# A change to a kernel

A Trainium2 kernel in raw Bass. Each change is traced through the code before it is run; then its result is given, and at the end why.

## The inputs

From the reference program:

~~~python
D_MODEL = 1024
BATCH = 1
SEQ = 512
DEPTH = 1
CHUNK = 64
Q_BLOCK = 128
A_HEADS = 8
A_HEAD_DIM = 64
A_WIDTH = A_HEADS * A_HEAD_DIM
B_HEADS = 8
B_Q_RANK = 256
B_KV_RANK = 128
B_NOPE = 64
B_ROPE = 32
B_V_DIM = 64
B_WIDTH = B_HEADS * B_V_DIM
ROPE_BASE = 10000.0
FFN_HIDDEN = 2816
NORM_EPS = 1e-6
NEG_INF = -1e30
IN_SIZES = (A_WIDTH, A_WIDTH, A_WIDTH, A_HEADS, B_Q_RANK, B_KV_RANK, B_ROPE, D_MODEL, D_MODEL)
IN_WIDTH = 3 * A_WIDTH + A_HEADS + B_Q_RANK + B_KV_RANK + B_ROPE + 2 * D_MODEL
NSA_HEADS = 16
NSA_KV_GROUPS = 2
NSA_HEADS_PER_GROUP = NSA_HEADS // NSA_KV_GROUPS
NSA_HEAD_DIM = 64
CMP_BLOCK = 32
CMP_STRIDE = 16
CMP_HIDDEN = 256
SLC_BLOCK = 64
SLC_TOPN = 16
WINDOW = 512
ROPE_THETA = 500000.0
ROPE_DIM = NSA_HEAD_DIM // 4
FORCED_SCORE = 1.0e4
RET_HEADS = 8
RET_KEY_DIM = 64
RET_VAL_DIM = 128
RET_CHUNK = 128
RET_ROPE_THETA = 10000.0
D_FF = 2816
EPS = 1e-6
GN_EPS = 1e-5
NEG_INF_2 = -1e30
NSA_Q_W = NSA_HEADS * NSA_HEAD_DIM
D_IN = sum(IN_WIDTHS)
def setup_inputs(seed=0):
    out = dict(first_inputs(seed))
    for name, value in second_inputs(seed + 1).items():
        if name != "x":
            out[name + "_2"] = value
    return out
def setup_inputs(seed=0):
    import zlib
    import numpy as np
    out = dict(_drawn_inputs(seed))
    spreads = {}
    factors = {'q_a_norm_g': 8.0,
     'kv_a_norm_g': 6.924,
     'b_gate': 8.0,
     'ffn1_norm_2': 5.867,
     'mix_norm_2': 4.389,
     'cmp_pos_emb_2': 52.201,
     'ret_gn_gain_2': 23.613,
     'ffn2_norm_2': 20.52,
     'final_norm_2': 22.416}
    for name, (base, spread) in spreads.items():
        noise = np.random.default_rng([zlib.crc32(name.encode()), seed]).standard_normal(out[name].shape)
        drawn = base * np.exp(spread * noise) if base else spread * noise
        out[name] = __import__('jax').numpy.asarray(drawn.astype(out[name].dtype))
    for name, factor in factors.items():
        out[name] = (out[name] * factor).astype(out[name].dtype)
    return out
~~~

## The kernel

This version passes the check below. Parts that the changes do not touch are left out, as marked.

~~~python
from contextlib import ExitStack
import numpy as np
import concourse.bass as bass
from concourse import mybir
P = 128
D = 1024
S = 512
KT = D // P
TB = S // P
FF = 2816
FT = FF // P
RING = 4
LOOKAHEAD = 2
CW = KT * P
# ... lines 15 to 43 left out
COLS = {}
# ... lines 45 to 52 left out
def build_program(nc, stream, xt, cols, tables, rows, decays, pos, w2, out):
    top = ExitStack()
    with top:
        origin = -(-nc.sbuf_base // 32) * 32
        top.enter_context(nc.sbuf_tensor("arena", [P, (nc.sbuf_top - nc.sbuf_base) // 4 - 16], F32))
        def sb(name, shape, dt, at):
            assert origin + at + 4 * int(np.prod(shape[1:])) <= nc.sbuf_usable_end, name
            return nc.alloc_sbuf_tensor_at(name, shape, dt, offset=origin + at)
        def sem(name):
            return top.enter_context(nc.semaphore(name))
        K = 1024
        T2 = 2 * K
        w_raw = sb("w_raw", [P, 2, CW], F32, 0)
        w_hi = sb("w_hi", [P, RING, CW], F32R, 8 * K)
        w_lo = sb("w_lo", [P, RING, CW], F32R, 24 * K)
        x = sb("x", [P, KT, S], F32, 40 * K)
        xn_hi = sb("xn_hi", [P, KT, S], F32R, 56 * K)
        xn_lo = sb("xn_lo", [P, KT, S], F32R, 72 * K)
        ident = sb("ident", [P, P], F32, 88 * K)
        ones = sb("ones", [P, P], F32, 88 * K + 512)
        col = sb("col", [P, P], F32, 89 * K)
# ... lines 74 to 76 left out
        norm_r = sb("norm_r", [P, S], F32, 96 * K)
        small = sb("small", [P, 128], F32, 98 * K)
        w2_sb = sb("w2_sb", [P, 4, P], F32, 99 * K)
        A0 = 101 * K
        N0 = 199 * K
# ... lines 82 to 91 stand in the diff
        split_lo = sem("w_split_lo")
        used = sem("chunks_used")
        consts_in = sem("consts_in")
        consts_made = sem("consts_made")
        x_in, col_in = [sem(f"x_in{n}") for n in range(4)], sem("col_in")
        passed = sem("passed")
        stored = sem("stored")
        def place(first, j, i=0, n=0):
# ... lines 100 to 105 left out
        def low_part(dve, ring, slot):
# ... lines 107 to 109 left out
        def ahead(part, eng, first, j, i=0, n=0):
            if n or first + j + LOOKAHEAD < CHUNKS:
                part(eng, *place(first, j + LOOKAHEAD, i, n))
        def apart(eng):
            eng.sem_inc(passed, 1)
        def finished(eng, first, j, i=0, n=0):
            ring, slot = place(first, j, i, n)
            eng.wait_ge(used, RING * ring + (slot + 1 + RING))
        def ready(pe, first, j, i=0, n=0):
            ring, slot = place(first, j, i, n)
            pe.wait_ge(split_lo, RING * ring + (slot + 1))
            return slot
        def mm3(to, a_hi, a_lo, b_hi, b_lo, start=True, stop=True):
            nc.tensor.matmul(to, a_hi, b_hi, start=start, stop=False, skip_group_check=True)
            nc.tensor.matmul(to, a_hi, b_lo, start=False, stop=False, skip_group_check=True)
            return nc.tensor.matmul(to, a_lo, b_hi, start=False, stop=stop, skip_group_check=True)
        def mm2(to, both, first, second, start=True, stop=True):
            nc.tensor.matmul(to, both, first, start=start, stop=False, skip_group_check=True)
            return nc.tensor.matmul(to, both, second, start=False, stop=stop, skip_group_check=True)
        def tile_chunk(slot, to, b_hi, b_lo, at=0, tiles=KT, normed=None):
            order = normed[1] if normed else list(range(tiles))
            for n, k in enumerate(order):
                if normed:
                    nc.tensor.wait_ge(normed[0][0], normed[0][1] - len(order) + n + 1)
                last = mm3(to, w_hi[:, slot, (at + k) * P:(at + k + 1) * P], w_lo[:, slot, (at + k) * P:(at + k + 1) * P],
                           b_hi[:, k, :], b_lo[:, k, :], n == 0, n == tiles - 1)
            return last
        norm_sems = {k: sem(f"norm_{k}") for k in ("squared", "summed", "root", "recip", "scaled", "hi", "lo", "low", "added")}
        norms = dict.fromkeys(norm_sems, 0)
        def count_up(**added):
            before = dict(norms)
            for k, n in added.items():
                norms[k] += n
            return before
# ... lines 144 to 168 left out
        def joint_gains(dve):
# ... lines 170 to 174 left out
            nc.vector.tensor_scalar(weights, weights, EPS, None, ALU.add).then_inc(gains_made, 1)
        def joint_root(act):
            act.wait_ge(gains_made, 3)
            weights = col[:, COLS["weights"]:COLS["weights"] + KT]
            nc.scalar.activation(weights, weights, ACT.Sqrt).then_inc(gains_made, 1)
        ffn_sems = {k: sem(f"ffn_{k}") for k in ("scaled", "silu", "product", "hi", "lo", "x", "done")}
# ... lines 181 to 189 stand in the diff
            nb = count_up(squared=KT, summed=1, root=1, recip=1, hi=KT, low=KT, added=KT - 1)
            first_one, b = ffns[0] == 0, FT * ffns[0]
# ... lines 192 to 199 stand in the diff
            def pe_part(pe):
                slots = []
                for j in range(2):
                    slots.append(ready(pe, first_in, j))
                    if j == 0:
                        pe.wait_ge(s["product"], b + 1)
                        pe.wait_ge(m["hi"], nb["hi"] + banks_free)
# ... lines 207 to 223 left out
                for k in range(KT):
                    if k == KT // 2:
                        pe.wait_ge(m["added"], nb["added"] + KT - 1)
                        nc.tensor.matmul(banks[7][:], ones[:], total_sq, start=True, stop=True,
                                         skip_group_check=True).then_inc(m["summed"], 1)
                    w = slice(k * P, (k + 1) * P)
                    last = mm3(banks[3][:], w_hi[:, slot, w], w_lo[:, slot, w], xn_hi[:, k, :], xn_lo[:, k, :], k == 0,
                               k == KT - 1)
                last.then_inc(used, 1)
                for j in range(4):
                    slot = ready(pe, first_in, 4 + j)
# ... lines 235 to 246 stand in the diff
                    for o in (range(KT) if stop else (4, 5, 6, 0, 1, 2, 3, 7)):
                        if start and o in (0, 2):
                            pe.wait_ge(s["product"], b + FT + 1 + o // 2)
# ... lines 250 to 257 stand in the diff
                if joint:
                    pe.wait_ge(f["added"], KT)
                    nc.tensor.matmul(banks[7][:], ones[:], fin_r[:], start=True, stop=True).then_inc(f["summed"], 1)
                for j in range(4):
                    down(j, j, j == 0, False)
                with pe.Fori(0, FT // 4 - 1) as i:
                    for j in range(4):
                        down(j + 4, i * 4 + (j + 4), False, False, i, N_DOWN)
                if not lb:
                    for j in range(FT // 4 * 4, FT):
                        down(j, j, False, j == FT - 1)
                    return
                slots = {}
                for j in (FT - 2, FT - 1):
                    pe.wait_ge(s["lo"], j + (b + 3))
                    slots[j] = ready(pe, first_down, j)
# ... lines 274 to 282 stand in the diff
                        end.then_inc(s["done"], 1)
                if closing:
                    last_sum(pe)
            def last_sum(pe):
                pe.wait_ge(s["x"], x_before + (3 if opened else 1))
                pe.wait_ge(m["added"], lb["added"] + KT - 3)
                nc.tensor.matmul(last_bank[:], ones[:], total_sq, start=True, stop=False, skip_group_check=True)
                for k in (KT - 2, KT - 1):
                    pe.wait_ge(m["squared"], lb["squared"] + k + 1)
                    end = nc.tensor.matmul(last_bank[:], ones[:], squares[:, k % 4, :], start=False, stop=k == KT - 1,
                                           skip_group_check=True)
                end.then_inc(m["summed"], 1)
            def act_part(act):
                if joint:
                    act.wait_ge(gains_made, 4)
                for k in range(KT):
                    act.wait_ge(source_done[0], source_done[1] + k)
                    nc.scalar.activation(xn_hi[:, k, :], x[:, k, :], ACT.Identity,
                                         scale=col[:, gain + k:gain + k + 1]).then_inc(m["hi"], 1)
                ahead(high_part, act, first_in, 0)
                for k in range(KT):
                    if k == 2:
                        ahead(high_part, act, first_in, 1)
                    if k >= 4:
                        act.wait_ge(m["added"], nb["added"] + max(k - 4, 1))
                    weight = COLS["weights"] + k
                    nc.scalar.activation(squares[:, k % 4, :], x[:, k, :], ACT.Square,
                                         scale=col[:, weight:weight + 1] if joint else 1.0).then_inc(m["squared"], 1)
                ahead(high_part, act, first_in, 2)
                ahead(high_part, act, first_in, 3)
                act.wait_ge(m["summed"], nb["summed"] + 1)
# ... lines 314 to 341 stand in the diff
                    nc.scalar.activation(small[:, 0:1], eps, ACT.Sqrt)
                    for k in range(KT):
                        act.wait_ge(s["x"], x_before + k + 1)
                        if k >= 4:
                            act.wait_ge(m["added"], lb["added"] + max(k - 4, 1))
                        nc.scalar.activation(squares[:, k % 4, :], x[:, k, :], ACT.Square).then_inc(m["squared"], 1)
                        if opened:
                            nc.scalar.activation(xg_hi[:, k, :], x[:, k, :], ACT.Identity,
                                                 scale=col[:, opened + k:opened + k + 1]).then_inc(m["hi"], 1)
# ... lines 351 to 354 left out
            def stream_down(eng, part):
                with eng.Fori(0, FT // 4) as i:
                    for j in range(4):
                        ahead(part, eng, first_down, j, i, N_DOWN)
# ... lines 359 to 361 left out
            def dve_part(dve):
                if first_one:
                    dve.sem_inc(s["product"], 2)
                for k in range(KT):
                    dve.wait_ge(m["hi"], nb["hi"] + k + 1)
                    nc.vector.scalar_tensor_tensor(xn_lo[:, k, :], x[:, k, :], col[:, gain + k:gain + k + 1],
                                                   xn_hi[:, k, :], ALU.mult, ALU.subtract).then_inc(m["low"], 1)
                for j in range(4):
                    ahead(low_part, dve, first_in, j)
# ... lines 371 to 401 stand in the diff
                    nc.vector.reciprocal(fin_r[:], fin_r[:]).then_inc(f["root"], 1)
                    dve.wait_ge(f["root"], 2)
                    for k in range(KT):
                        at = joint + k
                        nc.vector.scalar_tensor_tensor(x[:, k, :], x[:, k, :], col[:, at:at + 1], fin_r[:], ALU.mult,
                                                       ALU.mult).then_inc(f["scaled"], 1)
# ... lines 408 to 438 left out
            def pool_part(pool):
                if first_one:
                    pool.sem_inc(s["lo"], 2)
                pool.wait_ge(m["low"], nb["low"] + KT)
                for k in range(1, KT):
                    pool.wait_ge(m["squared"], nb["squared"] + k + 1)
                    if k > 1:
# ... lines 446 to 471 stand in the diff
        def link(eng, s):
            count = [0]
            def step(instruction):
                instruction.then_inc(s, 1)
                count[0] += 1
                eng.wait_ge(s, count[0])
# ... lines 478 to 534 left out
        def attention(q_raw, k_raw, v_raw, y_tile, scale, latent, fg):
# ... lines 536 to 623 left out
                nc.scalar.activation(y1[r, h // 2 + y_tile, :], banks[6 + h % 2][other, :], ACT.Copy).then_inc(s["half"], 1)
            def joined(dve, h):
                dve.wait_ge(s["half"], h + 1 + z["half"])
                r, to = halves(h % 2)[0], h // 2 + y_tile
                apart(dve)
                nc.vector.tensor_tensor(y1[r, to, :], y1[r, to, :], banks[6 + h % 2][r, :], ALU.add).then_inc(s["out"], 1)
            def units_act(act, between):
                def highs(h, blocks):
                    for kb in blocks:
                        act.wait_ge(s["turned"], 4 * h + kb + 1 + z["turned"])
                        at_least(act, s["summed"], 4 * (h - 1) + kb + 1, z["summed"])
                        nc.scalar.activation(pt_hi[:, KOFF[kb]:KOFF[kb + 1]], banks[4 + kb % 2][:, 0:S - kb * P],
                                             ACT.Copy).then_inc(s["hi"], 1)
# ... lines 637 to 669 left out
            def scaled(dve, h):
# ... lines 671 to 677 left out
                    nc.vector.tensor_scalar(at, at, inverse[:, n:n + 1], None, ALU.mult).then_inc(s["scaled"], 1)
# ... lines 679 to 705 left out
            return (z, score, units_pe, stage, stage_low, stage_v, stage_v_low, exps, units_act, biased, scaled, units_dve,
                    units_pool)
        r_token = small[:, 64:68]
        def mixer1():
            s, m, a = att_sems, norm_sems, {k: sem(f"b1_{k}") for k in (
# ... lines 711 to 717 stand in the diff
             a_pool) = attention(qk_raw, qk_raw[:, 4:8, :], v_raw, 0, 0.125, False, fga)
            (bz, b_score, b_pe, b_stage, b_stage_low, b_stage_v, b_stage_v_low, b_exps, b_act, b_biased, b_scaled, b_dve,
             b_pool) = attention(mq, mk, mv, 4, 96.0 ** -0.5, True, fgb)
            rotated = slice(64, P)
            done_a = dict(atts)
# ... lines 723 to 1061 left out
            def pool_part(pool):
# ... lines 1063 to 1103 left out
                def lows_of_y(pool, k):
                    pool.wait_ge(merge_sems["y_hi"], k + 1)
                    nc.gpsimd.tensor_tensor(y1_lo[:, k, :], y1[:, k, :], y1_hi[:, k, :], ALU.subtract
                                            ).then_inc(merge_sems["y_lo"], 1)
                b_pool(pool, between_b)
                lows_of_y(pool, 7)
            ROPE_PARTS = 17
            return act_part, pe_part, dve_part, pool_part
# ... lines 1112 to 1117 stand in the diff
            pool.dma_start(m1_first[:, T], g1_d[2 * T:2 * T + 2].rearrange("g p s -> p g s")).then_inc(gates_in[T], 16)
        def more_gates_to(pool, T):
            t = T // 2 % 2
            pool.wait_ge(gates_in[1 - t], 32 if T == 6 else 16)
            pool.dma_start(m1_more[:, T - 2:T], g1_d[2 * T:2 * T + 4].rearrange("(t g) p s -> p t g s", g=2)
                           ).then_inc(gates_in[1 - t], 16)
        def merged_out(pe, s, c0, fo, m_hi, m_lo, first_gated=0):
            slots = [ready(pe, fo, j) for j in range(2)]
# ... lines 1126 to 1141 left out
        def merge_one():
            s, c0 = merge_sems, dict(merges)
# ... lines 1144 to 1148 left out
            def pe_part(pe):
                pe.wait_ge(att_sems["biased"], atts["biased"])
                def half(T, slot, g):
# ... lines 1152 to 1157 left out
                slots = []
# ... lines 1159 to 1168 left out
                        pe.wait_ge(att_sems["lo"], atts["lo"])
# ... lines 1170 to 1196 left out
                dve.sem_inc(s["gated"], 4)
# ... lines 1198 to 1211 left out
                pool.sem_inc(s["lo"], 2)
# ... lines 1213 to 1218 left out
                    nc.gpsimd.tensor_tensor(m1_temp(T, 0), m1_temp(T, 0), m1_temp(T, 1), ALU.add).then_inc(s["sum"], 1)
                    pool.wait_ge(s["hi"], T + 1 + c0["hi"])
                    nc.gpsimd.tensor_tensor(m1_lo[:, T, :], m1_temp(T, 0), m1_hi[:, T, :], ALU.subtract).then_inc(s["lo"], 1)
# ... lines 1222 to 1291 left out
        a_hi = sb("a_hi", [P, KT, S], F32R, A0 + 32 * K)
        a_lo = sb("a_lo", [P, KT, S], F32R, A0 + 16 * K)
# ... lines 1294 to 1324 left out
                            pe.wait_ge(norm_sems["hi"], opened["hi"] + k + 1)
# ... lines 1326 to 1513 left out
                        nc.vector.tensor_copy(pre[:, kv, :], banks[4 + kv][:, 0:256]).then_inc(t["hid"], 1)
# ... lines 1515 to 1790 left out
                def highs(U, blocks):
                    for kb in blocks:
                        act.wait_ge(s["turned"], 4 * U + kb + 1 + z["turned"])
                        if U:
                            act.wait_ge(s["summed"], summed_by(U - 1) - 3 + kb + z["summed"])
                        nc.scalar.activation(npt_hi[:, KOFF[kb]:KOFF[kb + 1]],
                                             banks[4 + kb % 2][:, 0:S - kb * P], ACT.Copy).then_inc(s["hi"], 1)
# ... lines 1798 to 1907 left out
                    nc.vector.tensor_scalar(at, at, inverse[:, n:n + 1], None, ALU.mult).then_inc(s["scaled"], 1)
# ... lines 1909 to 1922 left out
                def joined(i, j):
                    dve.wait_ge(s["half"], 2 * i + j + 1 + z["half"])
                    r = halves(j)[0]
                    apart(dve)
                    nc.vector.tensor_tensor(a_raw[r, i, :], a_raw[r, i, :], banks[6][r, :], ALU.add).then_inc(s["out"], 1)
# ... lines 1928 to 2086 left out
                def highs(h):
                    for n, kb in enumerate(ORDER_K):
                        act.wait_ge(s["weighted"], 4 * h + n + 1)
                        at_least(act, s["summed"], 4 * (h - 1) + n + 1)
                        nc.scalar.activation(ws_hi[:, KOFF[kb]:KOFF[kb + 1]], weighted[:, KOFF[kb]:KOFF[kb + 1]],
                                             ACT.Copy).then_inc(s["hi"], 1)
# ... lines 2093 to 2206 left out
        def pair_by_parts(pe, first, to, b_hi, b_lo, high, low):
            slots = []
# ... lines 2209 to 2218 left out
            for j in range(2):
                for k in range(KT):
                    if j == 0:
                        pe.wait_ge(low[0], low[1] + k + 1)
                    last = nc.tensor.matmul(to[j][:], w_hi[:, slots[j], k * P:(k + 1) * P], b_lo[:, k, :], start=False,
                                            stop=k == KT - 1, skip_group_check=True)
                last.then_inc(used, 1)
        def merge_two(ret, r_low):
            s, c0 = merge_sems, dict(merges)
# ... lines 2228 to 2233 stand in the diff
            def tile_of(n):
                return 2 * (n // 4) + n % 2, n // 2 % 2
            def summands(T):
                return 4 * (T // 2) + 3 + T % 2 + 4 + c0["gated"]
            def pe_part(pe):
                for branch, (y_hi, y_lo) in enumerate(((a_hi, a_lo), (r_hi, r_lo))):
# ... lines 2240 to 2250 left out
                merged_out(pe, s, c0, fo, m2_hi, m2_lo, 12)
            def act_part(act):
                def high_of_sum(T):
                    act.wait_ge(s["sum"], T + 1 + c0["sum"])
                    nc.scalar.activation(m2_hi[:, T, :], m2_temps[:, T, 0, :], ACT.Copy).then_inc(s["hi"], 1)
                for n in range(N):
# ... lines 2257 to 2263 stand in the diff
                        high_of_sum(T - 1)
                    if n % 4 == 0 and n:
# ... lines 2266 to 2271 left out
            def dve_part(dve):
                dve.sem_inc(s["gated"], 4)
# ... lines 2274 to 2283 left out
                for j in range(KT):
                    ahead(low_part, dve, fo, j)
                    finished(dve, fo, j)
                    nc.vector.tensor_tensor(x[:, j, :], x[:, j, :], banks[j % 4][:], ALU.add).then_inc(s["x"], 1)
            def pool_part(pool):
                pool.sem_inc(s["lo"], 2)
                pool.wait_ge(gm_saved, 16 * KT)
                pool.wait_ge(ga_saved, 16 * KT)
# ... lines 2292 to 2298 stand in the diff
                for T in (0, 2):
                    second_gates_to(T)
                for T in range(KT):
                    if T in (1, 3):
                        second_gates_to(T + 3)
                    pool.wait_ge(s["gated"], summands(T))
# ... lines 2305 to 2315 left out
        second, retained = mixer2(scaled_parts(COLS["mix2"]), f1[4], *f1[5:])
# ... lines 2317 to 2320 left out
        block = top.enter_context(nc.Block())
# ... lines 2322 to 2381 left out
    at = np.cumsum([0, 512, 512, 512, 8, 256, 128, 32, D, D])
# ... lines 2383 to 2395 left out
def pack_cols(a):
# ... lines 2397 to 2405 left out
    half = np.float32(10000.0) ** (-np.arange(16, dtype=np.float32) / 16)
# ... lines 2407 to 2415 left out
    row, at = np.arange(P)[:, None], np.arange(S)[None, :]
# ... lines 2417 to 2422 left out
def pack_second(a):
    w = a["w_in_2"][0]
    at = np.cumsum([0, D, P, P, P, P, P, P, 48, S, S, D, D, D, D])
    (q, kc, vc, ks, vs, kw, vw, g, rq, rk, rv, rg, ga, gr) = (w[:, i:j] for i, j in zip(at[:-1], at[1:]))
    order = np.concatenate([np.arange(0, 16), np.arange(32, 48), np.arange(16, 32), np.arange(48, 64)])
    order = (64 * np.arange(8)[:, None] + order).reshape(-1)
# ... lines 2429 to 2481 left out
~~~

## The check

Each version is built for the chip and then run in the instruction-level simulator with its race detector on. The run must end, and the outputs must be finite and agree with the reference within bounds. A version can fail by a data race, a semaphore race, a deadlock, NaN or inf, wrong values, a read of memory that it has not written, or a refusal by the build. The simulator fills memory that was never written with NaN and refuses most reads of bytes that still belong to an earlier tile.

## Change 1, to the kernel above

~~~diff
--- before.py
+++ after.py
@@ -82,10 +82,21 @@
         cumul_raw = sb("cumul_raw", [P, S], F32, 195 * K)
         sq = sb("sq", [P, 2, S], F32, N0)
         squares = sb("squares", [P, 4, S], F32, N0)
-        h_hi = sb("h_hi", [P, FT * S], F32R, A0)
-        h_lo = sb("h_lo", [P, FT * S], F32R, A0 + 44 * K)
-        silu = sb("silu", [P, 2, S], F32, A0 + 88 * K)
-        hid = sb("hid", [P, 2, S], F32, A0 + 92 * K)
+        H = S // 2
+        HT = KT // 2
+        h = sb("h", [P, FT * S], F32, A0)
+        scaled_x = sb("scaled_x", [P, KT, S], F32, A0 + 12 * K)
+        t_raw = sb("t_raw", [P, 4, HT, H], F32, A0 + 28 * K)
+        t_hi = sb("t_hi", [P, 4, HT, H], F32R, A0 + 44 * K)
+        t_lo = sb("t_lo", [P, 4, HT, H], F32R, A0 + 60 * K)
+        down_hi = sb("down_hi", [P, 4, S], F32R, A0 + 60 * K)
+        down_lo = sb("down_lo", [P, 4, S], F32R, A0 + 68 * K)
+        s_hi = sb("s_hi", [P, 4, HT * P], F32R, A0 + 76 * K)
+        s_lo = sb("s_lo", [P, 4, HT * P], F32R, A0 + 84 * K)
+        hid = sb("hid", [P, S], F32, A0 + 92 * K)
+        snaps = sb("snaps", [P, 4, H], F32, A0 + 92 * K)
+        s_raw = sb("s_raw", [P, 2, 2, HT * P], F32, N0)
+        silu = [sb(f"silu{n}", [P, S], F32, at * K) for n, at in enumerate((90, 94))]
         banks = [top.enter_context(nc.psum_tensor(f"bank{b}", [P, S], F32)) for b in range(8)]
         loaded = [sem("w_loaded0"), sem("w_loaded1")]
         split_hi = sem("w_split_hi")
@@ -181,9 +192,15 @@
         fin_sems = {k: sem(f"fin_{k}") for k in ("square", "added", "summed", "root", "scaled")}
         fin_out = sem("fin_out")
         fin_r = sb("fin_r", [P, S], F32, A0 + 96 * K)
+        joint_sq = sb("joint_sq", [P, S], F32, A0 + 42 * K)
         xg_hi = sb("xg_hi", [P, KT, S], F32R, A0 + 16 * K)
         xg_lo = sb("xg_lo", [P, KT, S], F32R, A0 + 44 * K)
         ffns = [0]
+        FIRST_BODY = 2
+        BODIES = FT // 2 - FIRST_BODY
+        C1, C3, C2, C4 = range(4)
+        S2, S1, S3, S4 = range(4)
+        S_AT = ((0, 0), (1, 1), (1, 0), (0, 1))
         def feed_forward(name, factor, gain, source_done, banks_free, joint=None, closing=None, opened=None):
             first_in, first_down = FIRST[f"{name}_in"], FIRST[f"{name}_down"]
             s, m, f = ffn_sems, norm_sems, fin_sems
@@ -192,8 +209,31 @@
             x_before, done_before = KT * ffns[0], (KT - 1) * ffns[0]
             ffns[0] += 1
             N_IN, N_DOWN = 4, 4
+            c, c0 = merge_sems, dict(merges)
+            for k, n in (("sum", 4), ("hi", 4), ("lo", 4), ("gate", KT), ("gated", 0)):
+                merges[k] += n + 4 * BODIES
+            pb = count_up(scaled=5 * BODIES)["scaled"]
+            gates_loaded = list(gates_n)
+            for g in range(2):
+                gates_n[g] += 16 * BODIES
+            def summed(i, n=4):
+                return 4 * i + (c0["sum"] - 4 + n)
+            def part_made(k, i, n):
+                return 4 * i + (c0[k] - 4 + n)
+            def snapped(i, n):
+                return 4 * i + (c0["gate"] + n)
+            def combined(i, n):
+                return 4 * i + (c0["gated"] - 8 + n)
+            def multiplied(i, n):
+                return 5 * i + (pb - 10 + n)
+            def h_tile(i, t, half=None):
+                if half is None:
+                    return h[:, bass.ds(i * 2 * S + t * S, S)]
+                return h[:, bass.ds(i * 2 * S + t * S + half * H, H)]
+            def s_of(n):
+                return s_raw[:, S_AT[n][0], S_AT[n][1], :]
             SECOND = (4, 5, 2, 3)
-            total_sq = hid[:, 0, :]
+            total_sq = hid[:]
             lb = count_up(squared=KT, added=KT - 3, summed=1, root=1, recip=1) if closing or opened else None
             ob = count_up(hi=KT, low=KT) if opened else None
             last_bank = banks[2] if opened else banks[0]
@@ -235,12 +275,44 @@
                     if j == 2:
                         pe.wait_ge(s["product"], b + 4)
                     tile_chunk(slot, banks[SECOND[j]][:], xn_hi, xn_lo).then_inc(used, 1)
-                with pe.Fori(2, FT // 2) as i:
-                    for j in range(4):
-                        slot = ready(pe, first_in, j, i, N_IN)
-                        if j % 2 == 0:
-                            pe.wait_ge(s["product"], 2 * i + (b + j // 2 + 1))
-                        tile_chunk(slot, banks[j][:], xn_hi, xn_lo).then_inc(used, 1)
+                def block(to, a_hi, a_lo, b_hi, b_lo, start=True, stop=True):
+                    for k in range(HT):
+                        w = slice(k * P, (k + 1) * P)
+                        last = mm3(to, a_hi[:, w], a_lo[:, w], b_hi[:, k, :], b_lo[:, k, :], start and k == 0,
+                                   stop and k == HT - 1)
+                    return last
+                lower, upper, left, right = slice(0, HT), slice(HT, KT), slice(0, H), slice(H, S)
+                a1, a2 = slice(0, HT * P), slice(HT * P, KT * P)
+                to_x, to_y, to_z, to_w = (banks[n][:, 0:H] for n in (0, 1, 4, 5))
+                pe.wait_ge(c["lo"], c0["lo"] + 4)
+                with pe.Fori(FIRST_BODY, FT // 2) as i:
+                    gate = ready(pe, first_in, 0, i, N_IN)
+                    pe.wait_ge(s["product"], 2 * i + (b + 1))
+                    block(to_x, w_hi[:, gate, a1], w_lo[:, gate, a1], xn_hi[:, lower, left], xn_lo[:, lower, left],
+                          stop=False).then_inc(m["scaled"], 1)
+                    block(to_y, w_hi[:, gate, a2], w_lo[:, gate, a2], xn_hi[:, upper, left], xn_lo[:, upper, left]
+                          ).then_inc(used, 1)
+                    up = ready(pe, first_in, 1, i, N_IN)
+                    block(to_w, w_hi[:, up, a2], w_lo[:, up, a2], t_hi[:, C4], t_lo[:, C4]).then_inc(used, 1)
+                    plain = ready(pe, first_in, 2, i, N_IN)
+                    pe.wait_ge(s["product"], 2 * i + (b + 2))
+                    block(banks[2][:], w_hi[:, plain, a1], w_lo[:, plain, a1], xn_hi[:, lower, :], xn_lo[:, lower, :],
+                          stop=False)
+                    pe.wait_ge(c["lo"], part_made("lo", i, 1))
+                    pe.wait_ge(c["gate"], snapped(i, 1))
+                    block(to_x, s_hi[:, S2], s_lo[:, S2], t_hi[:, C2], t_lo[:, C2], False, False).then_inc(m["scaled"], 1)
+                    pe.wait_ge(c["lo"], part_made("lo", i, 2))
+                    block(to_z, s_hi[:, S1], s_lo[:, S1], t_hi[:, C1], t_lo[:, C1], stop=False).then_inc(m["scaled"], 1)
+                    block(banks[2][:], w_hi[:, plain, a2], w_lo[:, plain, a2], xn_hi[:, upper, :], xn_lo[:, upper, :],
+                          False).then_inc(used, 1)
+                    pe.wait_ge(c["lo"], part_made("lo", i, 4))
+                    pe.wait_ge(c["gate"], snapped(i, 3))
+                    block(to_x, s_hi[:, S3], s_lo[:, S3], t_hi[:, C3], t_lo[:, C3], False).then_inc(m["scaled"], 1)
+                    pe.wait_ge(c["gate"], snapped(i, 4))
+                    block(to_z, s_hi[:, S4], s_lo[:, S4], xn_hi[:, upper, right], xn_lo[:, upper, right], False
+                          ).then_inc(m["scaled"], 1)
+                    slot = ready(pe, first_in, 3, i, N_IN)
+                    tile_chunk(slot, banks[3][:], xn_hi, xn_lo).then_inc(used, 1)
                 def down(j, k, start, stop, i=0, n=0):
                     pe.wait_ge(s["lo"], k + (b + 3))
                     slot = ready(pe, first_down, j, i, n)
@@ -250,8 +322,8 @@
                         if joint and start and o == 7:
                             pe.wait_ge(f["root"], 1)
                         w = slice(o * P, (o + 1) * P)
-                        last = mm3(banks[o][:], w_hi[:, slot, w], w_lo[:, slot, w], h_hi[:, bass.ds(k * S, S)],
-                                   h_lo[:, bass.ds(k * S, S)], start, stop)
+                        last = mm3(banks[o][:], w_hi[:, slot, w], w_lo[:, slot, w], down_hi[:, j % 4, :],
+                                   down_lo[:, j % 4, :], start, stop)
                         if stop and o < KT - 1:
                             last.then_inc(s["done"], 1)
                     last.then_inc(used, 1)
@@ -274,9 +346,8 @@
                 for o in range(KT):
                     w = slice(o * P, (o + 1) * P)
                     for j in (FT - 2, FT - 1):
-                        at = slice(j * S, (j + 1) * S)
-                        end = mm3(banks[o][:], w_hi[:, slots[j], w], w_lo[:, slots[j], w], h_hi[:, at], h_lo[:, at], False,
-                                  j == FT - 1)
+                        end = mm3(banks[o][:], w_hi[:, slots[j], w], w_lo[:, slots[j], w], down_hi[:, j % 4, :],
+                                  down_lo[:, j % 4, :], False, j == FT - 1)
                         if o == KT - 1:
                             end.then_inc(used, 1)
                     if o < KT - 1:
@@ -314,28 +385,61 @@
                 nc.scalar.activation(norm_r[:], banks[7][:], ACT.Sqrt,
                                      bias=col[:, COLS["eps2" if joint else "eps"]:COLS["eps2" if joint else "eps"] + 1],
                                      scale=1.0 / D).then_inc(m["root"], 1)
-                def silus(t, i):
-                    act.wait_ge(s["scaled"], 4 * i + (2 * b + 2 * t + 1))
-                    nc.scalar.activation(silu[:, t, :], silu[:, t, :], ACT.Silu).then_inc(s["silu"], 1)
-                def highs(t, i):
-                    act.wait_ge(s["product"], 2 * i + (b + t + 3))
-                    nc.scalar.activation(h_hi[:, bass.ds(i * 2 * S + t * S, S)], hid[:, t, :],
-                                         ACT.Copy).then_inc(s["hi"], 1)
+                def silu_of(t, scaled):
+                    act.wait_ge(s["scaled"], scaled)
+                    nc.scalar.activation(silu[t][:], silu[t][:], ACT.Silu).then_inc(s["silu"], 1)
+                def t_high(n, order):
+                    act.wait_ge(c["sum"], c0["sum"] + order + 1)
+                    nc.scalar.activation(t_hi[:, n], t_raw[:, n], ACT.Copy).then_inc(c["hi"], 1)
+                def s_high(n, i):
+                    act.wait_ge(c["sum"], summed(i))
+                    nc.scalar.activation(s_hi[:, n], s_of(n), ACT.Copy).then_inc(c["hi"], 1)
+                def snap(n, bank, i):
+                    nc.scalar.activation(snaps[:, n], banks[bank][:, 0:H], ACT.Copy).then_inc(c["gate"], 1)
                 for t in range(4):
                     ahead(high_part, act, first_in, 4 + t)
-                    silus(t % 2, t // 2)
-                    highs(t % 2, t // 2)
-                with act.Fori(2, FT // 2) as i:
-                    for t in range(2):
-                        ahead(high_part, act, first_in, 2 * t, i, N_IN)
-                        silus(t, i)
-                        ahead(high_part, act, first_in, 2 * t + 1, i, N_IN)
-                        highs(t, i)
+                    if t == 0:
+                        for k in range(KT):
+                            nc.scalar.activation(scaled_x[:, k, :], x[:, k, :], ACT.Identity,
+                                                 scale=col[:, gain + k:gain + k + 1]).then_inc(c["gate"], 1)
+                    if t >= 2:
+                        for n in range(2 * (t - 2), 2 * (t - 1)):
+                            t_high(n, n)
+                    silu_of(t % 2, 4 * (t // 2) + 2 * b + 2 * (t % 2) + 1)
+                with act.Fori(FIRST_BODY, FT // 2) as i:
+                    ahead(high_part, act, first_in, 0, i, N_IN)
+                    act.wait_ge(c["gated"], combined(i, 0))
+                    act.wait_ge(m["scaled"], multiplied(i, 1))
+                    snap(0, 0, i)
+                    s_high(S2, i)
+                    s_high(S1, i)
+                    finished(act, first_in, 1, i, N_IN)
+                    snap(1, 5, i)
+                    ahead(high_part, act, first_in, 1, i, N_IN)
+                    s_high(S3, i)
+                    s_high(S4, i)
+                    ahead(high_part, act, first_in, 2, i, N_IN)
+                    act.wait_ge(m["scaled"], multiplied(i, 2))
+                    snap(2, 0, i)
+                    act.wait_ge(m["scaled"], multiplied(i, 3))
+                    snap(3, 4, i)
+                    ahead(high_part, act, first_in, 3, i, N_IN)
+                    silu_of(1, 4 * i + (2 * b + 1))
+                    silu_of(0, 4 * i + (2 * b + 2))
+                def down_high(j, k):
+                    act.wait_ge(s["product"], k + (b + 3))
+                    nc.scalar.activation(down_hi[:, j % 4, :], h[:, bass.ds(k * S, S)], ACT.Copy).then_inc(s["hi"], 1)
+                act.wait_ge(m["scaled"], pb + 5 * BODIES)
+                for j in range(2):
+                    down_high(j, j)
                 if joint:
                     act.wait_ge(f["summed"], 1)
                     nc.scalar.activation(fin_r[:], banks[7][:], ACT.Sqrt, bias=col[:, COLS["eps"]:COLS["eps"] + 1],
                                          scale=1.0 / D).then_inc(f["root"], 1)
-                stream_down(act, high_part)
+                with act.Fori(0, FT // 4) as i:
+                    for j in range(4):
+                        ahead(high_part, act, first_down, j, i, N_DOWN)
+                        down_high(j + 2, i * 4 + (j + 2))
                 last_of_stream(act, high_part)
                 if lb:
                     eps = col[:, COLS["eps"]:COLS["eps"] + 1]
@@ -371,31 +475,61 @@
                 dve.wait_ge(m["root"], nb["root"] + 1)
                 nc.vector.reciprocal(norm_r[:], norm_r[:]).then_inc(m["recip"], 1)
                 dve.wait_ge(m["recip"], nb["recip"] + 1)
-                def first_half(t, i, c, bank, n=0):
-                    dve.wait_ge(s["product"], 2 * i + (b + t + 1))
-                    finished(dve, first_in, c, i if n else 0, n)
-                    nc.vector.tensor_tensor(silu[:, t, :], banks[bank][:], norm_r[:], ALU.mult
-                                            ).then_inc(s["scaled"], 1)
-                def second_half(t, i, c, bank, n=0):
-                    dve.wait_ge(s["lo"], 2 * i + (b + t + 1))
-                    finished(dve, first_in, c, i if n else 0, n)
-                    nc.vector.tensor_tensor(hid[:, t, :], banks[bank][:], norm_r[:], ALU.mult
-                                            ).then_inc(s["scaled"], 1)
-                    dve.wait_ge(s["scaled"], 4 * i + (2 * b + 2 * t + 2))
-                    dve.wait_ge(s["silu"], 2 * i + (b + t + 1))
-                    nc.vector.tensor_tensor(hid[:, t, :], silu[:, t, :], hid[:, t, :], ALU.mult
-                                            ).then_inc(s["product"], 1)
+                def normed(to, bank, count):
+                    nc.vector.tensor_tensor(to, banks[bank][:], norm_r[:], ALU.mult).then_inc(s["scaled"], 1)
+                def gated(to, t, scaled, silus):
+                    dve.wait_ge(s["scaled"], scaled)
+                    dve.wait_ge(s["silu"], silus)
+                    nc.vector.tensor_tensor(to, silu[t][:], to, ALU.mult).then_inc(s["product"], 1)
+                def t_low(n):
+                    dve.wait_ge(c["hi"], c0["hi"] + n + 1)
+                    nc.vector.tensor_tensor(t_lo[:, n], t_raw[:, n], t_hi[:, n], ALU.subtract).then_inc(c["lo"], 1)
+                def s_low(n, i):
+                    dve.wait_ge(c["hi"], part_made("hi", i, n + 1))
+                    nc.vector.tensor_tensor(s_lo[:, n], s_of(n), s_hi[:, n], ALU.subtract).then_inc(c["lo"], 1)
+                def joined(to, bank, n):
+                    nc.vector.tensor_tensor(to, banks[bank][:, 0:H], snaps[:, n], ALU.add).then_inc(c["gated"], 1)
                 for t in range(4):
                     first, second = ((0, 1), (2, 3), (4, 5), (2, 3))[t]
-                    first_half(t % 2, t // 2, 2 * t, first)
+                    to = h[:, t * S:(t + 1) * S]
+                    dve.wait_ge(s["product"], t + b + 1)
+                    finished(dve, first_in, 2 * t)
+                    normed(silu[t % 2][:], first, 0)
                     ahead(low_part, dve, first_in, 4 + t)
-                    second_half(t % 2, t // 2, 2 * t + 1, second)
-                with dve.Fori(2, FT // 2) as i:
-                    for t in range(2):
-                        ahead(low_part, dve, first_in, 2 * t, i, N_IN)
-                        first_half(t, i, 2 * t, 2 * t, N_IN)
-                        ahead(low_part, dve, first_in, 2 * t + 1, i, N_IN)
-                        second_half(t, i, 2 * t + 1, 2 * t + 1, N_IN)
+                    if t >= 2:
+                        for n in range(2 * (t - 2), 2 * (t - 1)):
+                            t_low(n)
+                    finished(dve, first_in, 2 * t + 1)
+                    normed(to, second, 0)
+                    gated(to, t % 2, 2 * (t + b) + 2, t + b + 1)
+                with dve.Fori(FIRST_BODY, FT // 2) as i:
+                    ahead(low_part, dve, first_in, 0, i, N_IN)
+                    s_low(S2, i)
+                    s_low(S1, i)
+                    dve.wait_ge(s["product"], 2 * i + (b + 2))
+                    finished(dve, first_in, 0, i, N_IN)
+                    dve.wait_ge(c["gate"], snapped(i, 1))
+                    joined(silu[0][:, 0:H], 1, 0)
+                    ahead(low_part, dve, first_in, 1, i, N_IN)
+                    s_low(S3, i)
+                    s_low(S4, i)
+                    ahead(low_part, dve, first_in, 2, i, N_IN)
+                    ahead(low_part, dve, first_in, 3, i, N_IN)
+                    finished(dve, first_in, 2, i, N_IN)
+                    normed(silu[1][:], 2, 0)
+                    dve.wait_ge(m["scaled"], multiplied(i, 5))
+                    dve.wait_ge(c["gate"], snapped(i, 4))
+                    joined(silu[0][:, H:S], 4, 2)
+                    dve.wait_ge(c["gated"], combined(i, 2))
+                    nc.vector.tensor_tensor(silu[0][:], silu[0][:], norm_r[:], ALU.mult).then_inc(s["scaled"], 1)
+                    joined(h_tile(i, 0, 0), 0, 1)
+                    joined(h_tile(i, 0, 1), 0, 3)
+                    dve.wait_ge(c["gated"], combined(i, 4))
+                    nc.vector.tensor_tensor(h_tile(i, 0), h_tile(i, 0), norm_r[:], ALU.mult).then_inc(s["scaled"], 1)
+                    gated(h_tile(i, 0), 0, 4 * i + (2 * b + 3), 2 * i + (b + 2))
+                    finished(dve, first_in, 3, i, N_IN)
+                    normed(h_tile(i, 1), 3, 0)
+                    gated(h_tile(i, 1), 1, 4 * i + (2 * b + 4), 2 * i + (b + 1))
                 stream_down(dve, low_part)
                 if joint:
                     dve.wait_ge(f["root"], 1)
@@ -446,26 +580,58 @@
                         pool.wait_ge(m["added"], nb["added"] + k - 1)
                     nc.gpsimd.tensor_tensor(total_sq, squares[:, 0, :] if k == 1 else total_sq, squares[:, k % 4, :],
                                             ALU.add).then_inc(m["added"], 1)
-                def body(i):
-                    for t in range(2):
-                        pool.wait_ge(s["hi"], 2 * i + (b + t + 1))
-                        nc.gpsimd.tensor_tensor(h_lo[:, bass.ds(i * 2 * S + t * S, S)], hid[:, t, :],
-                                                h_hi[:, bass.ds(i * 2 * S + t * S, S)],
-                                                ALU.subtract).then_inc(s["lo"], 1)
-                if not joint:
-                    with pool.Fori(0, FT // 2) as i:
-                        body(i)
-                    return
-                body(0)
-                nc.gpsimd.tensor_tensor(fin_r[:], x[:, 0, :], x[:, 0, :], ALU.mult).then_inc(f["added"], 1)
-                with pool.Fori(1, KT) as i:
-                    body(i)
-                    pool.wait_ge(f["added"], i)
-                    nc.gpsimd.tensor_tensor(sq[:, 0, :], x[:, i, :], x[:, i, :], ALU.mult).then_inc(f["square"], 1)
-                    pool.wait_ge(f["square"], i)
-                    nc.gpsimd.tensor_tensor(fin_r[:], fin_r[:], sq[:, 0, :], ALU.add).then_inc(f["added"], 1)
-                with pool.Fori(KT, FT // 2) as i:
-                    body(i)
+                def raw_of(first):
+                    for g in range(2):
+                        pool.dma_start(s_raw[:, g].rearrange("p h w -> p (h w)"), stream[first + g]).then_inc(gates_in[g], 16)
+                def sums(i):
+                    for g in range(2):
+                        pool.wait_ge(gates_in[g], 16 * i + (gates_loaded[g] + 16 * (1 - FIRST_BODY)))
+                    a11, a12, a21, a22 = (s_raw[:, g, half, :] for g in range(2) for half in range(2))
+                    nc.gpsimd.tensor_tensor(a22, a21, a22, ALU.add).then_inc(c["sum"], 1)
+                    nc.gpsimd.tensor_tensor(a21, a11, a21, ALU.subtract).then_inc(c["sum"], 1)
+                    pool.wait_ge(c["sum"], summed(i, 2))
+                    nc.gpsimd.tensor_tensor(a11, a22, a11, ALU.subtract).then_inc(c["sum"], 1)
+                    pool.wait_ge(c["sum"], summed(i, 3))
+                    nc.gpsimd.tensor_tensor(a12, a12, a11, ALU.subtract).then_inc(c["sum"], 1)
+                def next_raw(i):
+                    pool.wait_ge(c["lo"], part_made("lo", i, 4))
+                    raw_of(4 * i + (first_in + 4))
+                def square_added(k, n):
+                    nc.gpsimd.tensor_tensor(joint_sq[:], x[:, k, :], x[:, k, :], ALU.mult).then_inc(f["square"], 1)
+                    pool.wait_ge(f["square"], n)
+                    pool.wait_ge(f["added"], n)
+                    nc.gpsimd.tensor_tensor(fin_r[:], fin_r[:], joint_sq[:], ALU.add).then_inc(f["added"], 1)
+                pool.wait_ge(m["added"], nb["added"] + KT - 1)
+                raw_of(first_in + 4 * FIRST_BODY)
+                pool.wait_ge(c["gate"], c0["gate"] + KT)
+                b11, b12 = (scaled_x[:, 0:HT, at:at + H] for at in (0, H))
+                b21, b22 = (scaled_x[:, HT:KT, at:at + H] for at in (0, H))
+                t1, t3, t2, t4 = (t_raw[:, n] for n in range(4))
+                nc.gpsimd.tensor_tensor(t1, b12, b11, ALU.subtract).then_inc(c["sum"], 1)
+                nc.gpsimd.tensor_tensor(t3, b22, b12, ALU.subtract).then_inc(c["sum"], 1)
+                pool.wait_ge(c["sum"], c0["sum"] + 2)
+                nc.gpsimd.tensor_tensor(t2, b22, t1, ALU.subtract).then_inc(c["sum"], 1)
+                pool.wait_ge(c["sum"], c0["sum"] + 3)
+                nc.gpsimd.tensor_tensor(t4, b21, t2, ALU.subtract).then_inc(c["sum"], 1)
+                sums(FIRST_BODY)
+                if joint:
+                    nc.gpsimd.tensor_tensor(fin_r[:], x[:, 0, :], x[:, 0, :], ALU.mult).then_inc(f["added"], 1)
+                    with pool.Fori(FIRST_BODY, FIRST_BODY + KT - 1) as i:
+                        next_raw(i)
+                        square_added(i - 1, i - 1)
+                        sums(i + 1)
+                with pool.Fori(FIRST_BODY + (KT - 1 if joint else 0), FT // 2 - 1) as i:
+                    next_raw(i)
+                    sums(i + 1)
+                def down_low(j, k):
+                    pool.wait_ge(s["hi"], k + (b + 1))
+                    nc.gpsimd.tensor_tensor(down_lo[:, j % 4, :], h[:, bass.ds(k * S, S)], down_hi[:, j % 4, :],
+                                            ALU.subtract).then_inc(s["lo"], 1)
+                for j in range(2):
+                    down_low(j, j)
+                with pool.Fori(0, FT // 4) as i:
+                    for j in range(4):
+                        down_low(j + 2, i * 4 + (j + 2))
             recip_done = (m["recip"], lb["recip"] + 1) if lb else None
             return act_part, pe_part, dve_part, pool_part, (s["x"], x_before + 1), last_sum, recip_done, ob
         parts = []
@@ -711,7 +877,7 @@
                 "qk", "v", "fk", "c", "f_dve", "f_act", "lft_t", "lft_hi", "lft_lo", "cum", "negc", "pos", "rope", "sin",
                 "mq", "mk", "mv", "ready", "token")}
             nb = count_up(squared=KT, summed=1, root=1, recip=1, hi=KT, low=KT, added=KT - 1)
-            total_sq = hid[:, 0, :]
+            total_sq = hid[:]
             b = count_up(squared=3, summed=2, root=2, recip=2, scaled=3, hi=3, lo=3)
             fq, fc, ff, fv, fga, fu, fgb = (FIRST[f"b1_{n}"] for n in ("qk", "c", "fk", "v", "ga", "up", "gb"))
             (az, a_score, a_pe, a_stage, a_stage_low, a_stage_v, a_stage_v_low, a_exps, a_act, a_biased, a_scaled, a_dve,
@@ -1112,6 +1278,7 @@
         merge_sems = {k: sem(f"merge_{k}") for k in ("y_hi", "y_lo", "gate", "gated", "sum", "hi", "lo", "x")}
         merges = dict.fromkeys(("y", "gate", "gated", "sum", "hi", "lo", "x"), 0)
         gates_in, x_back = [sem(f"gates_in{t}") for t in range(2)], sem("x_back")
+        gates_n = [48, 32]
         def m1_temp(T, g):
             return m1_first[:, T, g, :] if T < 2 else m1_more[:, T - 2, g, :]
         def first_gates_to(pool, T):
@@ -2228,6 +2395,9 @@
             fm, fo = FIRST["b2_merge"], FIRST["b2_out"]
             N = 2 * KT
             BANKS = ((2, 0), (1, 4), (6, 3), (5, 7))
+            second_n = list(gates_n)
+            for t in range(2):
+                gates_n[t] += 64
             for k, n in (("y", 2 * KT), ("gate", N), ("gated", N + 4), ("sum", KT), ("hi", KT), ("lo", KT + 2),
                          ("x", KT + 4)):
                 merges[k] += n
@@ -2257,7 +2427,7 @@
                     T, branch = tile_of(n)
                     if n >= 2:
                         ahead(high_part, act, fm, n)
-                    act.wait_ge(gates_in[T // 2 % 2], 32 * (T // 4 + 1) + (48, 32)[T // 2 % 2])
+                    act.wait_ge(gates_in[T // 2 % 2], 32 * (T // 4 + 1) + second_n[T // 2 % 2])
                     nc.scalar.activation(m2_temps[:, T, branch, :], m2_temps[:, T, branch, :], ACT.Sigmoid
                                          ).then_inc(s["gate"], 1)
                     if n % 4 == 3:
@@ -2292,7 +2462,7 @@
                 def second_gates_to(T):
                     t = T // 2 % 2
                     if T >= 4:
-                        pool.wait_ge(gates_in[t], 32 + (48, 32)[t])
+                        pool.wait_ge(gates_in[t], 32 + second_n[t])
                     for g, dram in enumerate((ga_d, gm_d)):
                         pool.dma_start(m2_temps[:, T:T + 2, g, :], dram[T:T + 2].rearrange("t p s -> p t s")
                                        ).then_inc(gates_in[t], 16)
~~~

### Trace

1. Hunks in order.
- Layout: `h_hi`, `h_lo`, `silu`, `hid` become `h`, `scaled_x`, `t_raw/t_hi/t_lo`, `down_hi/down_lo`, `s_hi/s_lo`, `snaps`, `s_raw`, and two `silu` tiles at 90K and 94K.
- `joint_sq`, constants `S_AT`, `BODIES`; counters over `merges`, `gates_n`, `norms["scaled"]`.
- PE loop: seven half products in banks 0, 1, 4, 5, plain chunks in 2, 3. Down matmuls read `down_hi/down_lo`.
- ACT: `scaled_x`, highs, `snap`, `down_high`. DVE: `t_low`, `s_low`, `joined`. Pool: `raw_of`, `sums`, `square_added`, `down_low`.
- `total_sq = hid[:]` in the mixer; `gates_n` and `second_n` in the merges.

2. Bytes from A0. `h` is 22*2K = 0..44K, `scaled_x` 12..28K, `t_raw` 28..44K, `t_hi` 44..60K, `t_lo` 60..76K, `s_hi` 76..84K, `s_lo` 84..92K, `snaps` 92..96K, `fin_r` from 96K. `s_raw` is 8K at N0, exactly the size of `squares`. Body 3 writes h tile 6 at 12K over `scaled_x`. Pool read that in the T sums, and body 2 already needs them. Body 7 reaches 28K, long after `t_high` and `t_low`. `joint_sq` at 42..44K is last used with i=8, while tile 21 is written in body 10, behind `sums(10)`. These overlaps are ordered.

3. Algebra. `sums` leaves a22=S1=A21+A22, a21=S3=A11-A21, a11=S2=S1-A11, a12=S4=A12-S2. `S_AT` maps S2 to (0,0), S1 to (1,1), S3 to (1,0), S4 to (0,1), matching. T: t1=B12-B11, t3=B22-B12, t2=B22-t1, t4=B21-t2. Bank 1 plus snap 0 is A12*B21+A11*B11 = C11. Bank 4 plus snap 2 is P5+S4*B22+P1+P6 = C12. Bank 0 plus snap 1 is P1+P6+P7+A22*t4 = C21. Bank 0 plus snap 3 is C22. Rows 1 and 2 are chunks 4i (gate) and 4i+1 (up), going to `silu[0]` and tile 2i. All are right.

4. Counts at i=2. `part_made("lo",2,1)` = c0+5, after four T lows. `summed(2)` = c0+8. `snapped(2,1)` = c0+9, after KT=8 scaled tiles. `combined(2,0)` = c0. `multiplied(2,1)` = pb+1. At i=6 the last is pb+21; at i=10, `multiplied(10,5)` = pb+45 = pb+5*9. Totals added to `merges` are 40, 40, 40, 44, 36, matching the increments.

5. Does PE overwrite a bank still being read? Its top wait is `product` 2i+b+1. At i=2 that is b+5, three real products, so banks 0, 1, 4, 5 from head tiles 0 and 2 are free. The next wait, b+6, frees 2 and 3. At i=6, b+13 means product 0 of body 5, which follows the reads of banks 4 and 0. Bank 5 is read by snap 1, and PE had waited `snapped(i-1,3)`. Adding P6 waits for snap 0, P7 for snap 3, S4 for snap 4. The snaps of banks 0 and 4 read groups still open, whose matmuls all pass `skip_group_check=True`, and the PSUM page of the Trainium skill says the hardware allows a synchronised read of a partial sum.

6. After the loop, `down` starts with banks 4, 5, 6 and no product wait. Bank 4 is read by DVE in body 10. PE waits `lo` b+3, hence `down_high(0)`, which follows `silu_of(0, ...)` in ACT's queue; that waited for the scaling after `joined(silu[0][:, H:S], 4, 2)`. Bank 4 is free. Banks 0 and 2 wait for b+23 and b+24, the products of tiles 20 and 21.

7. Is `s_hi` rewritten under PE? ACT waits `multiplied(i,1)` at the top of body i, so all S products of i-1 are done. `s_low` follows that high. `snaps` waits `combined(i,0)`. `s_raw` is reloaded only after `part_made("lo",i,4)`; at i=2 that is c0+8. Its first load waits for `added`, after the last square is consumed.

8. Deadlock. PE body i needs chunks 4i and 4i+1, split by ACT and DVE in body i-1. Chunk 4i+2 comes from `ahead(0)` and 4i+3 from `ahead(1)`. ACT reaches `ahead(1)` after `finished(...,1)`, which PE's `up` block meets without new DVE work. P7 needs four S lows; DVE reaches S4 after chunk 0, snap 0 and ACT's highs, none dependent on P7. `silu_of(1)` runs before `silu_of(0)`, and DVE's scaled order is silu1, silu0, h0, h1, counts +1 to +4. No cycle appears.

9. Down ring. `down_high(j+2)` for tile 4i+j+2 follows `ahead(high_part)` of the same chunk. Its body is unprinted, but reusing that weight slot requires chunk 4i+j-2 used, the same PE reader as the `down_hi` slot. Two first tiles plus 5*4 give 22. Tiles 20, 21 land in slots 0, 1, as PE reads. `down_hi` over `t_lo` waits pb+45.

10. DMA counts. `sums(2)` waits `gates_loaded+16`; `next_raw(2)` loads first_in+12, chunk 4*3. `merge_two` adds two loads of 32 per semaphore, 64, as entered. [48, 32] matches merge one: three loads and two loads.

11. Pool: `a22 = a21 + a22` is followed at once by a write of a21, which the first reads. No wait stands between them. Could this be a race? It is a write after a read on one engine with the same partitions. The GPSIMD page of the Trainium skill has each core take its share of N before N+1, and its warning concerns partitions of a different core; here the partitions coincide. The dependent reads of S1 and S2 do wait, `summed(i,2)` and `summed(i,3)`. In `square_added`, RAW waits on `square` and `added` stand, and the next overwrite follows the waits within `sums`. This closes on order, with the race detector's strictness as residue.

12. `silu` at 90K and 94K lies beside names of left-out lines 74 to 76, so their owner cannot be judged. It is residual risk only. New operands are partition-0 aligned; Pool touches SBUF only.

13. Forecast: no printed line breaks. The riskiest new access is PE starting bank 4 in `down`, closed by `silu_of(0, 4*i + (2*b + 2))` ahead of `down_high(0, 0)`. The remaining doubts are the silu addresses and the unwaited overwrite of a21.

Verdict before the run: it passes the check (chance of passing: 68 in 100).

### Result

The version passed the check. It also gave the right result on a Trainium2 chip.

## Why change 1 passed

A near version was refused by the build:

~~~text
AssertionError: SBUF tensor qs_lo_86 offset=189570 not aligned to 32
  line 2642, in kernel: build_program(nc, **args, out=out)
  line 646, in build_program: qs_lo = sb("qs_lo", [P, S], F32R, W0 + T2)
  line 60, in sb: return nc.alloc_sbuf_tensor_at(name, shape, dt, offset=origin + at)
~~~

From that version to this one (the hunks that bear on the fault; 7 others are left out):

~~~diff
--- before.py
+++ after.py
@@ -199,5 +199,5 @@
         FIRST_BODY = 2
         BODIES = FT // 2 - FIRST_BODY
-        T1, T3, T2, T4 = range(4)
+        C1, C3, C2, C4 = range(4)
         S2, S1, S3, S4 = range(4)
         S_AT = ((0, 0), (1, 1), (1, 0), (0, 1))
@@ -291,5 +294,5 @@
                           ).then_inc(used, 1)
                     up = ready(pe, first_in, 1, i, N_IN)
-                    block(to_w, w_hi[:, up, a2], w_lo[:, up, a2], t_hi[:, T4], t_lo[:, T4]).then_inc(used, 1)
+                    block(to_w, w_hi[:, up, a2], w_lo[:, up, a2], t_hi[:, C4], t_lo[:, C4]).then_inc(used, 1)
                     plain = ready(pe, first_in, 2, i, N_IN)
                     pe.wait_ge(s["product"], 2 * i + (b + 2))
@@ -298,12 +301,12 @@
                     pe.wait_ge(c["lo"], part_made("lo", i, 1))
                     pe.wait_ge(c["gate"], snapped(i, 1))
-                    block(to_x, s_hi[:, S2], s_lo[:, S2], t_hi[:, T2], t_lo[:, T2], False, False).then_inc(m["scaled"], 1)
+                    block(to_x, s_hi[:, S2], s_lo[:, S2], t_hi[:, C2], t_lo[:, C2], False, False).then_inc(m["scaled"], 1)
                     pe.wait_ge(c["lo"], part_made("lo", i, 2))
-                    block(to_z, s_hi[:, S1], s_lo[:, S1], t_hi[:, T1], t_lo[:, T1], stop=False).then_inc(m["scaled"], 1)
+                    block(to_z, s_hi[:, S1], s_lo[:, S1], t_hi[:, C1], t_lo[:, C1], stop=False).then_inc(m["scaled"], 1)
                     block(banks[2][:], w_hi[:, plain, a2], w_lo[:, plain, a2], xn_hi[:, upper, :], xn_lo[:, upper, :],
                           False).then_inc(used, 1)
                     pe.wait_ge(c["lo"], part_made("lo", i, 4))
                     pe.wait_ge(c["gate"], snapped(i, 3))
-                    block(to_x, s_hi[:, S3], s_lo[:, S3], t_hi[:, T3], t_lo[:, T3], False).then_inc(m["scaled"], 1)
+                    block(to_x, s_hi[:, S3], s_lo[:, S3], t_hi[:, C3], t_lo[:, C3], False).then_inc(m["scaled"], 1)
                     pe.wait_ge(c["gate"], snapped(i, 4))
                     block(to_z, s_hi[:, S4], s_lo[:, S4], xn_hi[:, upper, right], xn_lo[:, upper, right], False
~~~

The most fragile printed point outside the schedule is a name. `build_program` sets `T2 = 2 * K`, or 2048, and later allocations use it as a byte step. The passing version names its T-matrix indices `C1, C3, C2, C4 = range(4)`, so `T2` keeps 2048.

The near version wrote `T1, T3, T2, T4 = range(4)` in the same function, which made `T2` equal to 2. Its message names `qs_lo = sb("qs_lo", [P, S], F32R, W0 + T2)` at offset 189570. Removing 2 gives 189568 = 32 * 5924. Adding 2048 instead gives 191616 = 32 * 5988. The 32-byte rule comes from the message, and the rebinding from Python scope in the code. The PE hunks only carry the new names to their uses.

Seven other hunks between the two versions are left out, so the printed code does not show what else differed.

The schedule itself holds by the counted waits: PE's `s["product"]` wait at the top of each body, the `snapped` waits before later sums enter banks 0 and 4, `combined(i, 0)` before `snaps` is rewritten, and `gates_loaded` for the raw loads.

The trace in hindsight. The forecast was right. Steps 5 to 8 decided it, with the bank, snapshot and split waits; their counts recompute correctly. Step 5 mislabels two of the snapshots, though: it counts from zero in "snap 0" and "snap 1", but P7 waits `snapped(i, 3)`, which is `snap(2, 0, i)`, and the S4 product waits `snapped(i, 4)`, which is `snap(3, 4, i)`; there is no snap 4. Step 4 is false at "at i=6 the last is pb+21": `multiplied(6,1)` is pb+21, and the last, `multiplied(6,5)`, is pb+25. No step tested new names against the function's existing ones, so the `T2` risk was not closed. Step 9 rested on the left-out slot code, step 10's match with merge one on left-out calls, and step 12 left lines 74 to 76 open. The result settles the silu addresses for the check, and the unwaited overwrite of `a21` for the race detector; the chip run also gave the right result.

To carry over. When a change adds short index names inside one long builder function, look for each name among the function's earlier constants and in later allocations that use it, such as `W0 + T2`.
